# A change to a kernel

A Trainium2 kernel in Tile for eight cores. Each change is traced through the code before it is run; then its result is given, and at the end why.

## The inputs

From the reference program:

~~~python
D_MODEL = 1024
BATCH = 1
SEQ = 512
DEPTH = 1
CHUNK = 64
MIX_WIDTH = D_MODEL
POOL_WIDTH = MIX_WIDTH // 2
POOL_WINDOWS = (2, 4, 8, 16)
POOL_GROUPS = len(POOL_WINDOWS)
POOL_GROUP_DIM = POOL_WIDTH // POOL_GROUPS
ATTN_WIDTH = MIX_WIDTH - POOL_WIDTH
HEAD_DIM = 64
N_Q_HEADS = ATTN_WIDTH // HEAD_DIM
N_KV_HEADS = 2
GQA_GROUP = N_Q_HEADS // N_KV_HEADS
KV_WIDTH = N_KV_HEADS * HEAD_DIM
WINDOW = 128
WINDOW_CHUNKS = max(1, int(round(WINDOW / CHUNK)))
IN_WIDTH = POOL_WIDTH + ATTN_WIDTH + 2 * KV_WIDTH
PEER_HEADS = 8
PEER_NKEYS = 128
PEER_EXPERTS = PEER_NKEYS * PEER_NKEYS
PEER_TOPK = 16
PEER_QDIM = 256
PEER_HALF = PEER_QDIM // 2
PEER_TOKEN_BLOCK = 128
PLE_DIM = 256
LN_EPS = 1e-5
DEEPNORM_ALPHA = (2.0 * DEPTH) ** 0.25
DEEPNORM_BETA = (8.0 * DEPTH) ** -0.25
kernel_name = "hybrid_pool_swa_peer_deepnorm"
_drawn_inputs = setup_float32
def setup_float32(seed: int = 0) -> dict:
    key = jax.random.key(0)
    ks = jax.random.split(key, 24)
    f32 = jnp.float32
    D = D_MODEL
    nrm = lambda k, shape, sc: jax.random.normal(k, shape, f32) * sc
    return {
        "x": nrm(ks[0], (BATCH, SEQ, D), 1.0),
        "p": nrm(ks[1], (DEPTH, BATCH, SEQ, PLE_DIM), 1.0),
        "ln_in_g": 1.0 + nrm(ks[2], (D,), 0.02),
        "ln_in_b": nrm(ks[3], (D,), 0.02),
        "w_in": nrm(ks[4], (DEPTH, D, IN_WIDTH), D ** -0.5),
        "pool_w": nrm(ks[5], (DEPTH, POOL_GROUPS, POOL_GROUP_DIM, POOL_GROUP_DIM), POOL_GROUP_DIM ** -0.5),
        "pool_scale": 1.0 + nrm(ks[6], (DEPTH, POOL_WIDTH), 0.02),
        "attn_sinks": nrm(ks[7], (DEPTH, N_Q_HEADS), 0.5),
        "w_o": nrm(ks[8], (DEPTH, MIX_WIDTH, D), MIX_WIDTH ** -0.5 * DEEPNORM_BETA),
        "ln1_g": 1.0 + nrm(ks[9], (DEPTH, D), 0.02),
        "ln1_b": nrm(ks[10], (DEPTH, D), 0.02),
        "peer_wq": nrm(ks[11], (DEPTH, D, PEER_HEADS * PEER_QDIM), D ** -0.5),
        "peer_subkeys": nrm(ks[12], (DEPTH, PEER_HEADS, 2, PEER_NKEYS, PEER_HALF), PEER_HALF ** -0.5),
        "peer_u": nrm(ks[13], (DEPTH, PEER_EXPERTS, D), D ** -0.5),
        "peer_v": nrm(ks[14], (DEPTH, PEER_EXPERTS, D), DEEPNORM_BETA),
        "ple_w": nrm(ks[15], (DEPTH, PLE_DIM, D), PLE_DIM ** -0.5 * DEEPNORM_BETA),
        "ple_gate_w": nrm(ks[16], (DEPTH, D, D), D ** -0.5),
        "ple_gate_b": nrm(ks[17], (DEPTH, D), 0.01),
        "ln2_g": 1.0 + nrm(ks[18], (DEPTH, D), 0.02),
        "ln2_b": nrm(ks[19], (DEPTH, D), 0.02),
    }
def setup_float32(seed=0):
    import zlib
    import numpy as np
    out = dict(_drawn_inputs(seed))
    spreads = {}
    factors = {'pool_scale': 2.742,
     'attn_sinks': 18.644,
     'ple_gate_b': 57.938,
     'ln2_g': 8.472,
     'ln2_b': 8.285}
    for name, (base, spread) in spreads.items():
        noise = np.random.default_rng([zlib.crc32(name.encode()), seed]).standard_normal(out[name].shape)
        drawn = base * np.exp(spread * noise) if base else spread * noise
        out[name] = __import__('jax').numpy.asarray(drawn.astype(out[name].dtype))
    for name, factor in factors.items():
        out[name] = (out[name] * factor).astype(out[name].dtype)
    return out
def setup_inputs():
    return {k: jnp.asarray(v).astype(jnp.bfloat16) for k, v in setup_float32(0).items()}
~~~

## The kernel

This version passes the check below. Lines that stand in the diff are not repeated here, as marked.

~~~python
import ml_dtypes
import numpy as np
import concourse.bass as bass
from concourse import mybir
BF = mybir.dt.bfloat16
F32 = mybir.dt.float32
I32 = mybir.dt.int32
OP = mybir.AluOpType
AF = mybir.ActivationFunctionType
AX = mybir.AxisListType
CORES = ("core_a", "core_b", "hbm")
ALPHA = 2.0 ** 0.25
EPS = 1e-5
NC8 = 8
T = 64
D = 1024
CH = 4
TC = T // CH
def input_shard_spec():
    return {
        "p": (None, None, CORES, None),
        "peer_u": (None, CORES, None),
        "peer_v": (None, CORES, None),
    }
def _cands():
    c = [(0, j) for j in range(16)]
    c += [(i, j) for i in range(1, 4) for j in range(8)]
    c += [(i, j) for i in range(4, 8) for j in range(3)]
    c += [(i, 0) for i in range(8, 16)]
    return c
def _percore_consts():
    out = np.zeros((NC8, 128, 4 * 64 + 4 * 128), np.float32)
    q = np.arange(64)
    for c in range(NC8):
        for gi, w in enumerate((2, 4, 8, 16)):
            M = np.zeros((128, 64), np.float32)
            for t in range(64):
                gt = c * 64 + t
                cnt = min(gt + 1, w)
                for b in range(w):
                    if gt - b < 0:
                        continue
                    s = t - b
                    M[s if s >= 0 else 128 + s, t] += 1.0 / cnt
                M[t, t] -= 1.0
            out[c, :, gi * 64:(gi + 1) * 64] = M
        for j in range(4):
            for h2 in range(2):
                slope = 2.0 ** (-(2 * j + h2 + 1))
                own = -slope * np.abs(q[:, None] - np.arange(64)[None, :])
                halo = -slope * np.abs(q[:, None] - (np.arange(64)[None, :] - 64))
                if c == 0:
                    halo[:] = -1e30
                b0 = 256 + j * 128
                out[c, h2 * 64:(h2 + 1) * 64, b0:b0 + 64] = own
                out[c, h2 * 64:(h2 + 1) * 64, b0 + 64:b0 + 128] = halo
    return out.astype(ml_dtypes.bfloat16)
def kernel(tc, ins, outs):
# ... lines 59 to 79 stand in the diff
        a = ap.unsqueeze(axis)
        shp = list(a.shape)
        shp[axis] = n
# ... lines 83 to 118 stand in the diff
        snk = st([128, 4], BF, "snk")
# ... lines 120 to 176 stand in the diff
                cc.wait_inc(sem, inc, acquire=[dst])
            vps = tr([128, 36], BF)
            nc.tensor.transpose(vps[:], vrow[:], idb[0:36, 0:36])
            vec = st([128, 36], F32, "vec")
            nc.vector.tensor_copy(vec[:], vps[:])
            def ln_stats(src_halves, npart, name):
                stats = st([npart, 2, 6], F32, name + "_st")
                for i, s in enumerate(src_halves):
                    nc.vector.bn_stats(stats[:, i, :], s)
                mv = st([npart, 2], F32, name + "_mv")
                nc.vector.bn_aggr(mv[:], stats[:])
                rstd = st([npart, 1], F32, name + "_rs")
                nc.vector.tensor_scalar(rstd[:], mv[:, 1:2], EPS, None, OP.add)
# ... lines 190 to 196 stand in the diff
                nc.vector.tensor_scalar(y0[:, sl], xt[:, sl], mv[:, 0:1], rstd[:], OP.subtract, OP.mult)
# ... lines 198 to 217 stand in the diff
            kT = st([128, 2, 128], BF, "kT")
# ... lines 219 to 225 stand in the diff
            qTa = st([128, 4, 64], BF, "qTa")
            nc.scalar.mul(qTa[:], qps[:], 0.125)
            vps2 = mm((128, 128))
            for k in range(8):
# ... lines 230 to 236 stand in the diff
            nc.scalar.copy(usb[:], ups[:])
            sps = mm((128, 4, 128))
            for j in range(4):
                nc.tensor.matmul(sps[0:64, j, :], qTa[0:64, j, :], kT[0:64, j // 2, :], start=True, stop=True)
                nc.tensor.matmul(sps[64:128, j, :], qTa[64:128, j, :], kT[64:128, j // 2, :], start=True, stop=True)
            ssb = st([128, 4, 128], F32, "ssb", "eq0")
            nc.vector.tensor_tensor(ssb[:], sps[:], abias, OP.add)
            mx = st([128, 4], F32, "mx")
            nc.vector.tensor_reduce(mx[:], ssb[:], AX.X, OP.max)
            nc.vector.tensor_tensor(mx[:], mx[:], snk[:], OP.max)
            nmx = st([128, 4], F32, "nmx")
            nc.vector.tensor_scalar(nmx[:], mx[:], -1.0, None, OP.mult)
            sd = st([128, 4], F32, "sd")
            nc.vector.tensor_tensor(sd[:], snk[:], mx[:], OP.subtract)
            es = st([128, 4], F32, "es")
            nc.scalar.activation(es[:], sd[:], AF.Exp)
            ee = st([128, 4, 128], BF, "ee")
            esum = st([128, 4], F32, "esum")
            for j in range(4):
                nc.scalar.activation(ee[:, j, :], ssb[:, j, :], AF.Exp, bias=nmx[:, j:j + 1], accum_out=esum[:, j:j + 1])
            den = st([128, 4], F32, "den")
            nc.vector.tensor_tensor(den[:], esum[:], es[:], OP.add)
            rec = st([128, 4], F32, "rec")
            nc.vector.reciprocal(rec[:], den[:])
            pr = st([128, 4, 128], BF, "pr", "qT0")
            nc.vector.tensor_tensor(pr[:], ee[:], bc(rec[:], 2, 128), OP.mult)
            prps = tr([128, 4, 128], BF)
            for j in range(4):
# ... lines 265 to 272 stand in the diff
            nc.scalar.copy(mixT[:, 4:8, :], ops[:])
            dps = mm((128, 4, 64))
            for g in range(4):
                nc.tensor.matmul(dps[:, g, :], usb[:, g * 128:(g + 1) * 128], pm[:, g, :], start=True, stop=True)
            dT = st([128, 4, 64], BF, "dT")
            nc.scalar.copy(dT[:], dps[:])
            yps = mm((128, 4, 64))
            for g in range(4):
# ... lines 281 to 317 stand in the diff
                        nc.vector.tensor_scalar(h1T[:, kk, :], ps[:, kk, :], vec[:, 16 + kk:17 + kk], vec[:, 24 + kk:25 + kk], OP.mult, OP.add)
                    else:
                        nc.scalar.activation(h1T[:, kk, :], ps[:, kk, :], AF.Identity, scale=vec[:, 16 + kk:17 + kk], bias=vec[:, 24 + kk:25 + kk])
            exchange(h1a[:], h1T[:], sems[0], repeat="R p k t -> S p R k t")
# ... lines 322 to 327 stand in the diff
            for h4 in range(4):
                ps = mm((128, 4, 64))
                for m in range(4):
                    for k in range(8):
                        nc.tensor.matmul(ps[:, m, :], wq[h4][:, k, m // 2, (m % 2) * 128:(m % 2) * 128 + 128], h1T[:, k, :], start=(k == 0), stop=(k == 7))
                qT = st([128, 4, 64], F32, f"qT{h4}", f"qT{h4 % 2}")
                nc.scalar.copy(qT[:], ps[:])
                ss = mm((128, 2, 128))
                for hh in range(2):
                    for p_ in range(2):
                        nc.tensor.matmul(ss[hh * 64:hh * 64 + 64, p_, :], qT[:, hh * 2 + p_, :], skT[:, (hh * 4 + h4) * 2 + p_, :], start=True, stop=True)
                nc.vector.scalar_tensor_tensor(sE[:, h4].bitcast(I32), ss[:].bitcast(I32), -128, ki[:, 0:256].rearrange("p (a n) -> p a n", a=2), OP.bitwise_and, OP.bitwise_or)
                for p_ in range(2):
# ... lines 341 to 346 stand in the diff
            vb = v16[:, :, 1, :]
            nc.vector.tensor_tensor(cmb[:, :, 0:16], vb, va[:, :, 0:1].broadcast_to([128, 4, 16]), OP.add)
            nc.vector.tensor_tensor(cmb[:, :, 16:40].rearrange("p h (i j) -> p h i j", i=3), bc(vb[:, :, 0:8], 2, 3), bc(va[:, :, 1:4], 3, 8), OP.add)
            nc.vector.tensor_tensor(cmb[:, :, 40:52].rearrange("p h (i j) -> p h i j", i=4), bc(vb[:, :, 0:3], 2, 4), bc(va[:, :, 4:8], 3, 3), OP.add)
            nc.vector.tensor_tensor(cmb[:, :, 52:60], va[:, :, 8:16], vb[:, :, 0:1].broadcast_to([128, 4, 8]), OP.add)
            nc.vector.scalar_tensor_tensor(cmb[:].bitcast(I32), cmb[:].bitcast(I32), -256, bc(ki[:, 256:256 + NCAND], 1, 4), OP.bitwise_and, OP.bitwise_or)
            c16 = st([128, 4, 16], F32, "c16")
            for h4 in range(4):
                nc.vector.max(c16[:, h4, 0:8], cmb[:, h4, :])
                nc.vector.match_replace(cm2[:, h4, :], c16[:, h4, 0:8], cmb[:, h4, :], -3.0e38)
                nc.vector.max(c16[:, h4, 8:16], cm2[:, h4, :])
# ... lines 358 to 364 stand in the diff
            nc.vector.tensor_copy(sid[:].rearrange("p a b c -> p (a b c)"), sid_i[:])
            cij_i = st([128, 2, 64], I32, "cij_i")
            cflat = c16[:].rearrange("p a b -> p (a b)").bitcast(I32)
            nc.vector.tensor_scalar(cij_i[:, 0, :], cflat, 255, 4, OP.bitwise_and, OP.logical_shift_right)
            nc.vector.tensor_scalar(cij_i[:, 1, :], cflat, 15, None, OP.bitwise_and)
            cij = st([128, 2, 4, 16], BF, "cij")
            nc.vector.tensor_copy(cij[:].rearrange("p s a b -> p (s a b)"), cij_i[:].rearrange("p s a -> p (s a)"))
            tri = st([128, 3, 4, 16], BF, "tri")
            for s_ in range(2):
                eq = st([128, 4, 16, 16], BF, f"eq{s_}")
                nc.vector.tensor_tensor(eq[:], bc(cij[:, s_], 2, 16), bc(iot16, 1, 4), OP.is_equal)
                nc.vector.tensor_tensor(eq[:], eq[:], bc(sid[:, :, s_, :], 3, 16), OP.mult)
                for w in (8, 4, 2):
                    nc.vector.tensor_tensor(eq[:, :, 0:w, :], eq[:, :, 0:w, :], eq[:, :, w:2 * w, :], OP.add)
                nc.vector.tensor_tensor(tri[:, s_], eq[:, :, 0, :], eq[:, :, 1, :], OP.add)
            gs = st([128, 4], F32, "gs")
            nc.vector.tensor_reduce(gs[:], ge[:], AX.X, OP.add)
            gri = st([128, 4], F32, "gri")
            nc.vector.reciprocal(gri[:], gs[:])
            nc.vector.tensor_tensor(tri[:, 2], ge[:], bc(gri[:], 2, 16), OP.mult)
            tps = tr([128, 3, 64], BF)
            for s_ in range(3):
                for hh in range(2):
                    sl = slice(64 * hh, 64 * hh + 64)
# ... lines 389 to 401 stand in the diff
                tsl = slice(c * TC, c * TC + TC)
                nc.vector.tensor_tensor(oa, iotE[:], bc(prs[:, 0, tsl], 1, 128), OP.is_equal)
                nc.vector.tensor_tensor(ob, iotE[:], bc(prs[:, 1, tsl], 1, 128), OP.is_equal)
                nc.vector.tensor_tensor(ob, ob, bc(prs[:, 2, tsl], 1, 128), OP.mult)
                gsd = st([128, 128, TC], BF, f"gsd{c}", f"gsd{c % 2}")
                for q4 in range(TC // 4):
                    ps = mm((128, 4, 128))
                    for tt in range(4):
                        t_ = q4 * 4 + tt
# ... lines 411 to 416 stand in the diff
                nc.tensor.transpose(pps[:, k, :], ptok[:, k * 128:(k + 1) * 128], idb[0:64, 0:64])
            nc.vector.tensor_scalar(pT[:], pps[:], 0.5, None, OP.mult)
            gwv = ins["ple_gate_w"][0].rearrange("(k p) n -> p k n", p=128)
            gw = []
            for i in range(2):
                t_ = st([128, 4, D], BF, f"gw{i}", f"A{i}")
                nc.sync.dma_start(out=t_[:], in_=gwv[:, 4 * i:4 * i + 4, :])
                gw.append(t_)
            plw = st([128, 2, D], BF, "plw", "A2")
            nc.sync.dma_start(out=plw[:], in_=ins["ple_w"][0].rearrange("(k p) n -> p k n", p=128))
            fin = st([64, D], F32, "fin", "S2")
            sg = st([64, D], F32, "sg", "SE")
            for hf in range(2):
                sl = slice(hf * 512, hf * 512 + 512)
                gp = mm((64, 512))
                for k in range(8):
                    nc.tensor.matmul(gp[:], h1T[:, k, :], gw[k // 4][:, k % 4, sl], start=(k == 0), stop=False)
                nc.tensor.matmul(gp[:], ones1[:], gb[:, sl], start=False, stop=True)
                nc.scalar.activation(sg[:, sl], gp[:], AF.Tanh, scale=0.5)
                pp = mm((64, 512))
                for k in range(2):
# ... lines 438 to 449 stand in the diff
                    nc.vector.tensor_tensor(gsl, gsl, gr[c][:].rearrange("p r a t -> p a r t")[:, a4 * 4:a4 * 4 + 4], OP.mult)
# ... lines 451 to 476 stand in the diff
~~~

## The check

Each version is built for the chip and then run in the instruction-level simulator with its race detector on. The run must end, and the outputs must be finite and agree with the reference within bounds. A version can fail by a data race, a semaphore race, a deadlock, NaN or inf, wrong values, a read of memory that it has not written, or a refusal by the build. The simulator fills memory that was never written with NaN and refuses most reads of bytes that still belong to an earlier tile. Tile gives a tile its slot at its first write; tiles of one tag take their slots in the order in which the code first writes them, while other ready work may be reordered; a deadlock over slots is found when the kernel is built.

## Change 1, to the kernel above

~~~diff
--- before.py
+++ after.py
@@ -59,21 +59,21 @@
     nc = tc.nc
     out = outs[0]
     bf = ml_dtypes.bfloat16
-    sel = np.zeros((128, CH, 64), np.float32)
-    for c in range(CH):
-        for r in range(NC8):
-            for t in range(TC):
-                sel[r * TC + t, c, c * TC + t] = 1.0
+    selw = np.zeros((128, 135), np.float32)
+    for r in range(NC8):
+        for t in range(TC):
+            selw[r * TC + t, 8 * t + 7] = 1.0
     eye = np.eye(128, dtype=np.float32)
-    cb = np.concatenate([eye, sel.reshape(128, -1),
-                         np.broadcast_to(np.repeat(np.arange(16), 16)[None], (128, 256))], axis=1)
+    cb = np.concatenate([eye, selw, np.broadcast_to(np.repeat(np.arange(16), 16)[None], (128, 256))], axis=1)
+    pi = np.arange(128)
+    cf = np.concatenate([eye, (pi[:, None] // 8 == pi[None, :] // 8) * 0.125], axis=1).astype(np.float32)
     cands = _cands()
     NCAND = len(cands)
     ci = np.concatenate([np.tile(np.arange(128), 2), [16 * i + j for i, j in cands]])
     ci = np.broadcast_to(ci[None], (128, 256 + NCAND)).astype(np.int32)
     k_pc = nc.inline_tensor(_percore_consts(), name="k_pc")
     k_b = nc.inline_tensor(cb.astype(bf), name="k_b")
-    k_f = nc.inline_tensor(eye, name="k_f")
+    k_f = nc.inline_tensor(np.ascontiguousarray(cf), name="k_f")
     k_i = nc.inline_tensor(np.ascontiguousarray(ci), name="k_i")
     groups = [list(range(8))]
     def bc(ap, axis, n):
@@ -83,36 +83,42 @@
         return a.broadcast_to(shp)
     with (
         tc.sbuf_pool(name="sb", bufs=1) as sb,
-        tc.tile_pool(name="dr", bufs=1, space=bass.MemoryType.DRAM) as dr,
-        tc.psum_pool(name="mmp", bufs=6) as mmp,
+        tc.psum_pool(name="mmp", bufs=3) as mmp,
+        tc.psum_pool(name="bgp", bufs=3) as bgp,
         tc.psum_pool(name="trp", bufs=2) as trp,
     ):
         def st(shape, dt, name, tag=None):
             return sb.tile(shape, dt, name=name, tag=tag or name)
         def mm(shape=(128, 512), dt=F32):
             return mmp.tile(list(shape), dt, name="mm", tag="mm")
+        def big(shape=(128, 512), dt=F32):
+            return bgp.tile(list(shape), dt, name="big", tag="big")
         def tr(shape, dt):
             return trp.tile(list(shape), dt, name="tr", tag="tr")
         pid = nc.sync.partition_id()
         xt = st([128, D], BF, "xt", "X")
-        pc = st([128, 768], BF, "pc")
         x2 = ins["x"][0]
         nc.sync.dma_start(out=xt[0:64, :], in_=x2[bass.ds(pid * 64, 64), :])
         nc.sync.dma_start(out=xt[64:128, :], in_=x2[bass.ds(((pid + 7) % 8) * 64, 64), :])
-        idf = st([128, 128], F32, "idf")
-        nc.scalar.dma_start(out=idf[:], in_=k_f[:, :])
-        vrow = st([36, 128], BF, "vrow")
-        for n, (src, cnt) in enumerate([(ins["ln_in_g"][:], 8), (ins["ln_in_b"][:], 8), (ins["ln1_g"][0], 8), (ins["ln1_b"][0], 8), (ins["pool_scale"][0], 4)]):
-            nc.gpsimd.dma_start(out=vrow[8 * n:8 * n + cnt, :], in_=src.rearrange("(a p) -> a p", p=128))
-        kb = st([128, 128 + CH * 64 + 256], BF, "kb")
-        nc.scalar.dma_start(out=kb[:], in_=k_b[:, :])
-        idb = kb[:, 0:128]
-        selt = kb[:, 128:128 + CH * 64].rearrange("p (c t) -> p c t", c=CH)
-        iot16 = kb[:, 128 + CH * 64:].rearrange("p (i k) -> p i k", i=16)
         w_in = st([128, 8, 1280], BF, "w_in", "C0")
         wi = ins["w_in"][0].rearrange("(k p) n -> p k n", p=128)
-        nc.sync.dma_start(out=w_in[:, 0:4, :], in_=wi[:, 0:4, :])
-        nc.sync.dma_start(out=w_in[:, 4:8, :], in_=wi[:, 4:8, :])
+        nc.sync.dma_start(out=w_in[:, :, 512:1280], in_=wi[:, :, 512:1280])
+        nc.sync.dma_start(out=w_in[:, :, 0:512], in_=wi[:, :, 0:512])
+        vrow = st([36, 128], BF, "vrow")
+        vsrc = [(ins["ln_in_g"][:], 8), (ins["ln_in_b"][:], 8), (ins["ln1_g"][0], 8), (ins["ln1_b"][0], 8), (ins["pool_scale"][0], 4)]
+        for n, (src, cnt) in enumerate(vsrc):
+            eng = nc.scalar if n < 3 else nc.gpsimd
+            eng.dma_start(out=vrow[8 * n:8 * n + cnt, :], in_=src.rearrange("(a p) -> a p", p=128))
+        kb = st([128, 128 + 135 + 256], BF, "kb")
+        nc.scalar.dma_start(out=kb[:], in_=k_b[:, :])
+        kf = st([128, 256], F32, "kf")
+        nc.scalar.dma_start(out=kf[:], in_=k_f[:, :])
+        idf = kf[:, 0:128]
+        grp8 = kf[:, 128:256]
+        idb = kb[:, 0:128]
+        selw_t = kb[:, 128:263]
+        iot16 = kb[:, 263:].rearrange("p (i k) -> p i k", i=16)
+        pc = st([128, 768], BF, "pc")
         nc.sync.dma_start(out=pc[:], in_=k_pc[bass.ds(pid, 1), :, :].squeeze(0))
         pm = pc[:, 0:256].rearrange("p (g t) -> p g t", g=4)
         abias = pc[:, 256:768].rearrange("p (j k) -> p j k", j=4)
@@ -120,57 +126,28 @@
         sk2 = ins["attn_sinks"][0].rearrange("(m g) -> g m", g=2)
         nc.gpsimd.dma_start(out=snk[0:64, :], in_=sk2[0:1, :].squeeze(0).partition_broadcast(64))
         nc.gpsimd.dma_start(out=snk[64:128, :], in_=sk2[1:2, :].squeeze(0).partition_broadcast(64))
-        pw = st([128, 4, 128], BF, "pw")
-        nc.gpsimd.dma_start(out=pw[:], in_=ins["pool_w"][0].rearrange("g c d -> c g d"))
-        ki = st([128, 256 + NCAND], I32, "ki")
-        nc.gpsimd.dma_start(out=ki[:], in_=k_i[:, :])
         bcs = {}
         for nm, src in [("ln_in_g", ins["ln_in_g"][:]), ("ln_in_b", ins["ln_in_b"][:])]:
             t_ = st([64, D], BF, "bc_" + nm, "bc" + nm[-2:])
-            nc.gpsimd.dma_start(out=t_[:], in_=src.partition_broadcast(64))
+            nc.sync.dma_start(out=t_[:], in_=src.partition_broadcast(64))
             bcs[nm] = t_
+        pw = st([128, 4, 128], BF, "pw")
+        nc.sync.dma_start(out=pw[:], in_=ins["pool_w"][0].rearrange("g c d -> c g d"))
         w_o = st([128, 8, D], BF, "w_o", "C1")
         wo = ins["w_o"][0]
         nc.sync.dma_start(out=w_o[:, 0:4, :], in_=wo[0:512, :].rearrange("(k p) n -> p k n", p=128))
         nc.sync.dma_start(out=w_o[:, 4:8, :], in_=wo[512:1024, :].rearrange("(k p) n -> p k n", p=128))
-        uv = ins["peer_u"][0].rearrange("(a p) d -> p a d", p=128)
-        uraw = []
-        for i in range(4):
-            t_ = st([128, 4, D], BF, f"uraw{i}", f"A{i}")
-            nc.sync.dma_start(out=t_[:], in_=uv[:, 4 * i:4 * i + 4, :])
-            uraw.append(t_)
-        skr = st([128, 16, 128], BF, "skr", "S2")
-        nc.sync.dma_start(out=skr[:], in_=ins["peer_subkeys"][0].rearrange("h p n d -> n (h p) d"))
-        wqv = ins["peer_wq"][0].rearrange("(k p) (hh h c) -> p k hh h c", p=128, hh=2, h=4)
-        wq = []
-        for h2 in range(2):
-            t2 = st([128, 2, 8, 2, 256], BF, f"wq{h2}", f"B{h2}")
-            for h in range(2):
-                for hh in range(2):
-                    nc.sync.dma_start(out=t2[:, h, :, hh, :], in_=wqv[:, :, hh, h2 * 2 + h, :])
-                wq.append(t2[:, h])
-        vt = []
-        vv = ins["peer_v"][0].rearrange("(a p) d -> p a d", p=128)
-        for i in range(2):
-            t_ = st([128, 8, D], BF, f"vt{i}", f"C{i}")
-            for hf in range(2):
-                nc.sync.dma_start(out=t_[:, 4 * hf:4 * hf + 4, :], in_=vv[:, 8 * i + 4 * hf:8 * i + 4 * hf + 4, :])
-            vt.append(t_)
-        ptok = st([64, 256], BF, "ptok")
-        nc.gpsimd.dma_start(out=ptok[:], in_=ins["p"][0, 0])
-        gb = st([1, D], BF, "gb")
-        nc.gpsimd.dma_start(out=gb[:], in_=ins["ple_gate_b"][0].unsqueeze(0))
-        iotE = st([128, 128, TC], BF, "iotE")
-        nc.gpsimd.iota(iotE[:], pattern=[[1, 128], [0, TC]], base=0, channel_multiplier=0, allow_small_or_imprecise_dtypes=True)
         ones1 = st([1, 64], BF, "ones1")
         nc.vector.memset(ones1[:], 1.0)
         mhalf = st([128, 1], F32, "mhalf")
         nc.vector.memset(mhalf[:], -0.5)
+        econ = st([128, 64], F32, "econ")
+        nc.vector.memset(econ[:], float(np.e))
         h1a = st([128, NC8, 8, T], BF, "h1a")
         gr = [st([128, NC8, 16, TC], BF, f"gr{c}") for c in range(CH)]
         rr = [st([128, D], BF, f"rr{c}") for c in range(CH)]
-        fin_all = dr.tile([NC8, T, D], BF, name="fin_all")
-        with tc.collective(replica_groups=groups, shared_outs=[h1a[:], *[g[:] for g in gr], *[r[:] for r in rr], fin_all[:]], sems=2 + 2 * CH) as cc:
+        fo = [st([128, NC8, 128], BF, f"fo{c}") for c in range(CH)]
+        with tc.collective(replica_groups=groups, shared_outs=[h1a[:], *[g[:] for g in gr], *[r[:] for r in rr], *[f[:] for f in fo]], sems=1 + 3 * CH) as cc:
             sems = cc.sems
             def exchange(dst, src, sem, **kw):
                 inc = cc.remote_dma_broadcast_einops(dst, src, remote_sem=sem, **kw)
@@ -190,7 +167,7 @@
                 nc.gpsimd.tensor_tensor(rstd[:], rstd[:], mhalf[0:npart, :], OP.pow)
                 return mv, rstd
             mv, rstd = ln_stats([xt[:, 0:512], xt[:, 512:1024]], 128, "ln0")
-            y0 = st([128, D], F32, "y0", "Y")
+            y0 = st([128, D], F32, "y0", "A3")
             hT = st([128, 8, 128], BF, "hT", "eq1")
             for hf in range(2):
                 sl = slice(hf * 512, hf * 512 + 512)
@@ -198,20 +175,16 @@
                 ps = tr([128, 4, 128], F32)
                 for k in range(4):
                     kk = hf * 4 + k
-                    nc.tensor.transpose(ps[:, k, :], y0[:, kk * 128:(kk + 1) * 128], idf[:])
+                    nc.tensor.transpose(ps[:, k, :], y0[:, kk * 128:(kk + 1) * 128], idf)
                 for k in range(4):
                     kk = hf * 4 + k
                     if k % 2 == 0:
                         nc.vector.tensor_scalar(hT[:, kk, :], ps[:, k, :], vec[:, kk:kk + 1], vec[:, 8 + kk:9 + kk], OP.mult, OP.add)
                     else:
                         nc.scalar.activation(hT[:, kk, :], ps[:, k, :], AF.Identity, scale=vec[:, kk:kk + 1], bias=vec[:, 8 + kk:9 + kk])
-            hres = st([64, D], F32, "hres")
+            hres = st([64, D], F32, "hres", "B1")
             nc.gpsimd.tensor_tensor(hres[:], y0[0:64, :], bcs["ln_in_g"][:], OP.mult)
             nc.gpsimd.tensor_tensor(hres[:], hres[:], bcs["ln_in_b"][:], OP.add)
-            for nm, src in [("ln1_g", ins["ln1_g"][0]), ("ln1_b", ins["ln1_b"][0])]:
-                t_ = st([64, D], BF, "bc_" + nm, "bc" + nm[-2:])
-                nc.gpsimd.dma_start(out=t_[:], in_=src.partition_broadcast(64))
-                bcs[nm] = t_
             kps = mm((128, 128))
             for k in range(8):
                 nc.tensor.matmul(kps[:], w_in[:, k, 1024:1152], hT[:, k, :], start=(k == 0), stop=(k == 7))
@@ -219,7 +192,7 @@
             for g in range(2):
                 nc.scalar.copy(kT[0:64, g, :], kps[64 * g:64 * g + 64, :])
                 nc.vector.tensor_copy(kT[64:128, g, :], kps[64 * g:64 * g + 64, :])
-            qps = mm((128, 4, 64))
+            qps = big((128, 4, 64))
             for j in range(4):
                 for k in range(8):
                     nc.tensor.matmul(qps[:, j, :], w_in[:, k, 512 + j * 128:640 + j * 128], hT[:, k, 0:64], start=(k == 0), stop=(k == 7))
@@ -230,7 +203,7 @@
                 nc.tensor.matmul(vps2[:], hT[:, k, :], w_in[:, k, 1152:1280], start=(k == 0), stop=(k == 7))
             vsb = st([128, 128], BF, "vsb")
             nc.scalar.copy(vsb[:], vps2[:])
-            ups = mm()
+            ups = big()
             for k in range(8):
                 nc.tensor.matmul(ups[:], hT[:, k, :], w_in[:, k, 0:512], start=(k == 0), stop=(k == 7))
             usb = st([128, 512], BF, "usb")
@@ -265,8 +238,8 @@
                 nc.tensor.transpose(prps[:, j, :], pr[:, j, :], idb)
             prT = st([128, 4, 128], BF, "prT", "qT1")
             nc.vector.tensor_copy(prT[:], prps[:])
-            mixT = st([128, 8, 64], BF, "mixT")
-            ops = mm((128, 4, 64))
+            mixT = st([128, 8, 64], BF, "mixT", "B0")
+            ops = big((128, 4, 64))
             for g in range(2):
                 for h2 in range(2):
                     nc.tensor.matmul(ops[64 * h2:64 * h2 + 64, 2 * g:2 * g + 2, :], vsb[:, 64 * g:64 * g + 64], prT[:, 2 * g:2 * g + 2, 64 * h2:64 * h2 + 64], start=True, stop=True)
@@ -281,37 +254,43 @@
                 nc.tensor.matmul(yps[:, g, :], pw[:, g, :], dT[:, g, :], start=True, stop=True)
             for g in range(4):
                 nc.scalar.activation(mixT[:, g, :], yps[:, g, :], AF.Copy, scale=vec[:, 32 + g:33 + g])
-            for a in range(16):
-                ps = tr([128, 8, 128], BF)
-                for k in range(8):
-                    nc.tensor.transpose(ps[:, k, :], uraw[a // 4][:, a % 4, k * 128:(k + 1) * 128], idb)
-                if a % 2 == 0:
-                    nc.scalar.copy(uraw[a // 4][:, a % 4, :], ps[:].rearrange("p k e -> p (k e)"))
-                else:
-                    nc.vector.tensor_copy(uraw[a // 4][:, a % 4, :], ps[:].rearrange("p k e -> p (k e)"))
-            skT = st([128, 16, 128], F32, "skT")
-            for q4 in range(2):
-                ps = tr([128, 8, 128], BF)
-                for k in range(8):
-                    nc.tensor.transpose(ps[:, k, :], skr[:, q4 * 8 + k, :], idb)
-                nc.scalar.copy(skT[:, q4 * 8:q4 * 8 + 8, :], ps[:])
+            iotE = st([128, 128, TC], BF, "iotE")
+            nc.gpsimd.iota(iotE[:], pattern=[[1, 128], [0, TC]], base=0, channel_multiplier=0, allow_small_or_imprecise_dtypes=True)
+            uv = ins["peer_u"][0].rearrange("(a p) d -> p a d", p=128)
+            uraw = []
+            for i in range(4):
+                t_ = st([128, 4, D], BF, f"uraw{i}", f"A{i}")
+                nc.sync.dma_start(out=t_[:], in_=uv[:, 4 * i:4 * i + 4, :])
+                uraw.append(t_)
+            skr = st([128, 16, 128], BF, "skr", "S2")
+            nc.sync.dma_start(out=skr[:], in_=ins["peer_subkeys"][0].rearrange("h p n d -> n (h p) d"))
+            for nm, src in [("ln1_g", ins["ln1_g"][0]), ("ln1_b", ins["ln1_b"][0])]:
+                t_ = st([64, D], BF, "bc_" + nm, "bc" + nm[-2:])
+                nc.sync.dma_start(out=t_[:], in_=src.partition_broadcast(64))
+                bcs[nm] = t_
+            ki = st([128, 256 + NCAND], I32, "ki")
+            nc.sync.dma_start(out=ki[:], in_=k_i[:, :])
+            ptok = st([64, 256], BF, "ptok")
+            nc.sync.dma_start(out=ptok[:], in_=ins["p"][0, 0])
+            gb = st([1, D], BF, "gb")
+            nc.sync.dma_start(out=gb[:], in_=ins["ple_gate_b"][:, :])
             r1 = hres
             for hf in range(2):
-                ps = mm((64, 512))
+                ps = big((64, 512))
                 for k in range(8):
                     nc.tensor.matmul(ps[:], mixT[:, k, :], w_o[:, k, hf * 512:hf * 512 + 512], start=(k == 0), stop=(k == 7))
                 sl = slice(hf * 512, hf * 512 + 512)
                 nc.vector.scalar_tensor_tensor(r1[:, sl], hres[:, sl], ALPHA, ps[:], OP.mult, OP.add)
             mv1, rs1 = ln_stats([r1[:, 0:512], r1[:, 512:1024]], 64, "ln1")
             h1T = st([128, 8, T], BF, "h1T")
-            y1 = st([64, D], F32, "y1", "Y")
+            y1 = st([64, D], F32, "y1", "C0")
             ps = tr([128, 8, 64], F32)
             for hf in range(2):
                 sl = slice(hf * 512, hf * 512 + 512)
                 nc.vector.tensor_scalar(y1[:, sl], r1[:, sl], mv1[:, 0:1], rs1[:], OP.subtract, OP.mult)
                 for k in range(4):
                     kk = hf * 4 + k
-                    nc.tensor.transpose(ps[:, kk, :], y1[:, kk * 128:(kk + 1) * 128], idf[0:64, 0:64])
+                    nc.tensor.transpose(ps[:, kk, :], y1[:, kk * 128:(kk + 1) * 128], kf[0:64, 0:64])
                 for k in range(4):
                     kk = hf * 4 + k
                     if k % 2 == 0:
@@ -322,6 +301,31 @@
             h1r = st([64, D], F32, "h1r")
             nc.gpsimd.tensor_tensor(h1r[:], y1[:], bcs["ln1_g"][:], OP.mult)
             nc.gpsimd.tensor_tensor(h1r[:], h1r[:], bcs["ln1_b"][:], OP.add)
+            wqv = ins["peer_wq"][0].rearrange("(k p) (hh h c) -> p k hh h c", p=128, hh=2, h=4)
+            wqa = st([128, 8, 2, 256], BF, "wqa", "B0")
+            wqb = st([128, 3, 8, 2, 256], BF, "wqb", "B1")
+            wq = [wqa[:], wqb[:, 0], wqb[:, 1], wqb[:, 2]]
+            for h in range(4):
+                for hh in range(2):
+                    nc.sync.dma_start(out=wq[h][:, :, hh, :], in_=wqv[:, :, hh, h, :])
+            vv = ins["peer_v"][0].rearrange("(a p) d -> p a d", p=128)
+            vt01 = st([128, 8, D], BF, "vt01", "C0")
+            nc.sync.dma_start(out=vt01[:, 0:4], in_=vv[:, 0:4, :])
+            nc.sync.dma_start(out=vt01[:, 4:8], in_=vv[:, 4:8, :])
+            for a in range(16):
+                ps = tr([128, 8, 128], BF)
+                for k in range(8):
+                    nc.tensor.transpose(ps[:, k, :], uraw[a // 4][:, a % 4, k * 128:(k + 1) * 128], idb)
+                if a % 2 == 0:
+                    nc.scalar.copy(uraw[a // 4][:, a % 4, :], ps[:].rearrange("p k e -> p (k e)"))
+                else:
+                    nc.vector.tensor_copy(uraw[a // 4][:, a % 4, :], ps[:].rearrange("p k e -> p (k e)"))
+            skT = st([128, 16, 128], F32, "skT")
+            for q4 in range(2):
+                ps = tr([128, 8, 128], BF)
+                for k in range(8):
+                    nc.tensor.transpose(ps[:, k, :], skr[:, q4 * 8 + k, :], idb)
+                nc.scalar.copy(skT[:, q4 * 8:q4 * 8 + 8, :], ps[:])
             sE = st([128, 4, 2, 128], F32, "sE", "SE")
             s2 = st([128, 4, 2, 128], F32, "s2", "S2")
             v16 = st([128, 4, 2, 16], F32, "v16")
@@ -341,6 +345,14 @@
                     nc.vector.max(v16[:, h4, p_, 0:8], sE[:, h4, p_, :])
                     nc.vector.match_replace(s2[:, h4, p_, :], v16[:, h4, p_, 0:8], sE[:, h4, p_, :], -3.0e38)
                     nc.vector.max(v16[:, h4, p_, 8:16], s2[:, h4, p_, :])
+            vt2 = st([128, 4, D], BF, "vt2", "B0")
+            nc.sync.dma_start(out=vt2[:], in_=vv[:, 8:12, :])
+            late = st([128, 12288], BF, "late", "B1")
+            vt3 = late[:, 0:4096].rearrange("p (a d) -> p a d", a=4)
+            nc.sync.dma_start(out=vt3, in_=vv[:, 12:16, :])
+            oh = late[:, 4096:12288].rearrange("p (b s i t) -> p b s i t", b=2, s=2, t=TC)
+            def vrows(a):
+                return vt01[:, a] if a < 8 else (vt2[:, a - 8] if a < 12 else vt3[:, a - 12])
             cmb = st([128, 4, NCAND], F32, "cmb")
             cm2 = st([128, 4, NCAND], F32, "cm2")
             va = v16[:, :, 0, :]
@@ -358,7 +370,7 @@
             cd = st([128, 4, 16], F32, "cd")
             nc.vector.tensor_tensor(cd[:], c16[:], c16[:, :, 0:1].broadcast_to([128, 4, 16]), OP.subtract)
             ge = st([128, 4, 16], F32, "ge")
-            nc.scalar.activation(ge[:], cd[:], AF.Exp)
+            nc.gpsimd.tensor_tensor(ge[:].rearrange("p a b -> p (a b)"), econ[:], cd[:].rearrange("p a b -> p (a b)"), OP.pow)
             sid_i = st([128, 128], I32, "sid_i")
             nc.vector.tensor_scalar(sid_i[:], v16[:].rearrange("p a b c -> p (a b c)").bitcast(I32), 127, None, OP.bitwise_and)
             sid = st([128, 4, 2, 16], BF, "sid")
@@ -389,13 +401,6 @@
                     nc.tensor.transpose(tps[sl, s_, :], tri[sl, s_].rearrange("p a b -> p (a b)"), idb[sl, sl])
             prs = st([128, 3, 64], BF, "prs")
             nc.vector.tensor_copy(prs[:], tps[:])
-            ga = st([128, 16, CH, NC8, TC], BF, "ga", "B0")
-            for a in range(16):
-                ps = mm()
-                for k in range(8):
-                    nc.tensor.matmul(ps[:].rearrange("p (r t) -> p r t", r=8), uraw[a // 4][:, a % 4, k * 128:(k + 1) * 128], h1a[:, :, k, :], start=(k == 0), stop=(k == 7))
-                nc.scalar.activation(ga[:, a], ps[:].rearrange("p (r c t) -> p c r t", r=8, c=CH), AF.Gelu)
-            oh = st([128, 2, 2, 128, TC], BF, "oh", "B1")
             for c in range(CH):
                 oa = oh[:, c % 2, 0]
                 ob = oh[:, c % 2, 1]
@@ -411,6 +416,12 @@
                         nc.tensor.matmul(ps[:, tt, :], ob[:, :, t_], oa[:, :, t_], start=True, stop=True)
                     nc.scalar.copy(gsd[:, :, q4 * 4:q4 * 4 + 4], ps[:].rearrange("p t a -> p a t"))
                 exchange(gr[c][:], gsd[:], sems[1 + c], rearrange="R p (S a) t -> S p R a t")
+            ga = st([128, 16, CH, NC8, TC], BF, "ga", "C1")
+            for a in range(16):
+                ps = big()
+                for k in range(8):
+                    nc.tensor.matmul(ps[:].rearrange("p (r t) -> p r t", r=8), uraw[a // 4][:, a % 4, k * 128:(k + 1) * 128], h1a[:, :, k, :], start=(k == 0), stop=(k == 7))
+                nc.scalar.activation(ga[:, a], ps[:].rearrange("p (r c t) -> p c r t", r=8, c=CH), AF.Gelu)
             pT = st([128, 2, 64], BF, "pT")
             pps = tr([128, 2, 64], BF)
             for k in range(2):
@@ -438,12 +449,12 @@
                     nc.tensor.matmul(pp[:], pT[:, k, :], plw[:, k, sl], start=(k == 0), stop=(k == 1))
                 nc.vector.scalar_tensor_tensor(sg[:, sl], sg[:, sl], 1.0, pp[:], OP.add, OP.mult)
                 nc.vector.scalar_tensor_tensor(fin[:, sl], h1r[:, sl], ALPHA, sg[:, sl], OP.mult, OP.add)
-            bcg = {}
-            for nm, src in [("ln2_g", ins["ln2_g"][0]), ("ln2_b", ins["ln2_b"][0])]:
-                t_ = st([64, D], BF, "bc_" + nm, "bc" + nm[-2:])
-                nc.gpsimd.dma_start(out=t_[:], in_=src.partition_broadcast(64))
-                bcg[nm] = t_
-            fps = [mm((64, 512)), mm((64, 512))]
+            fin2 = st([128, CH, 128], F32, "fin2")
+            for c in range(CH):
+                nc.sync.dma_start(out=fin2[:, c, :], in_=fin[c * TC:c * TC + TC, :].rearrange("t (u n) -> t u n", u=8))
+            gb2 = st([128, 2, 128], BF, "gb2")
+            for n, nm in enumerate(("ln2_g", "ln2_b")):
+                nc.sync.dma_start(out=gb2[:, n, :], in_=ins[nm][0].partition_broadcast(TC).rearrange("t (u n) -> t u n", u=8))
             for c in range(CH):
                 for a4 in range(4):
                     gsl = ga[:, a4 * 4:a4 * 4 + 4, c]
@@ -451,26 +462,36 @@
                 rs = st([128, D], BF, f"rs{c}", f"eq{c % 2}")
                 for hf in range(2):
                     sl = slice(hf * 512, hf * 512 + 512)
-                    ps = mm()
+                    ps = big()
                     for a in range(16):
-                        nc.tensor.matmul(ps[:], ga[:, a, c].rearrange("p r t -> p (r t)"), vt[a // 8][:, a % 8, sl], start=(a == 0), stop=(a == 15))
+                        nc.tensor.matmul(ps[:], ga[:, a, c].rearrange("p r t -> p (r t)"), vrows(a)[:, sl], start=(a == 0), stop=(a == 15))
                     if hf == 0:
                         nc.scalar.copy(rs[:, sl], ps[:])
                     else:
                         nc.vector.tensor_copy(rs[:, sl], ps[:])
                 exchange(rr[c][:], rs[:], sems[1 + CH + c], rearrange="R (S t) f -> S (R t) f")
-                for hf in range(2):
-                    sl = slice(hf * 512, hf * 512 + 512)
-                    nc.tensor.matmul(fps[hf][:], selt[:, c, :], rr[c][:, sl], start=(c == 0), stop=(c == CH - 1))
-            for hf in range(2):
-                sl = slice(hf * 512, hf * 512 + 512)
-                nc.vector.tensor_tensor(fin[:, sl], fin[:, sl], fps[hf][:], OP.add)
-            mv2, rs2 = ln_stats([fin[:, 0:512], fin[:, 512:1024]], 64, "ln2")
-            ob_ = st([64, D], BF, "outb", "X")
-            for hf in range(2):
-                sl = slice(hf * 512, hf * 512 + 512)
-                nc.vector.tensor_scalar(fin[:, sl], fin[:, sl], mv2[:, 0:1], rs2[:], OP.subtract, OP.mult)
-                nc.vector.tensor_tensor(fin[:, sl], fin[:, sl], bcg["ln2_g"][:, sl], OP.mult)
-                nc.vector.tensor_tensor(ob_[:, sl], fin[:, sl], bcg["ln2_b"][:, sl], OP.add)
-            exchange(fin_all[:], ob_[:], sems[1 + 2 * CH], repeat="R t f -> S R t f")
-            nc.sync.dma_start(out=out[0].rearrange("(r t) f -> r t f", r=8), in_=fin_all[:])
+                fp = mm((128, 128))
+                for u in range(8):
+                    nc.tensor.matmul(fp[:], selw_t[:, 7 - u:135 - u], rr[c][:, u * 128:u * 128 + 128], start=(u == 0), stop=(u == 7))
+                w = st([128, 128], F32, f"w{c}", f"w{c % 2}")
+                nc.vector.tensor_tensor(w[:], fp[:], fin2[:, c, :], OP.add)
+                s6 = st([128, 6], F32, f"s6{c}", f"s6{c % 2}")
+                nc.vector.bn_stats(s6[:], w[:])
+                m2 = st([128, 2], F32, f"m2{c}", f"m2{c % 2}")
+                nc.vector.bn_aggr(m2[:], s6[:])
+                nc.vector.scalar_tensor_tensor(m2[:, 1:2], m2[:, 0:1], m2[:, 0:1], m2[:, 1:2], OP.mult, OP.add)
+                gp = mm((128, 2))
+                nc.tensor.matmul(gp[:], grp8, m2[:], start=True, stop=True)
+                ms = st([128, 2], F32, f"ms{c}", f"ms{c % 2}")
+                nc.vector.tensor_copy(ms[:], gp[:])
+                mm_ = st([128, 1], F32, f"mq{c}", f"mq{c % 2}")
+                nc.vector.tensor_tensor(mm_[:], ms[:, 0:1], ms[:, 0:1], OP.mult)
+                vr = st([128, 1], F32, f"vr{c}", f"vr{c % 2}")
+                nc.vector.scalar_tensor_tensor(vr[:], ms[:, 1:2], EPS, mm_[:], OP.add, OP.subtract)
+                nc.gpsimd.tensor_tensor(vr[:], vr[:], mhalf[:], OP.pow)
+                nc.vector.tensor_scalar(w[:], w[:], ms[:, 0:1], vr[:], OP.subtract, OP.mult)
+                nc.vector.tensor_tensor(w[:], w[:], gb2[:, 0, :], OP.mult)
+                ob_ = st([128, 128], BF, f"ob{c}", f"ob{c % 2}")
+                nc.vector.tensor_tensor(ob_[:], w[:], gb2[:, 1, :], OP.add)
+                exchange(fo[c][:], ob_[:], sems[1 + 2 * CH + c], repeat="R p n -> S p R n")
+                nc.sync.dma_start(out=out[0].rearrange("(r c t) (u n) -> c (t u) r n", r=8, c=CH, u=8)[c], in_=fo[c][:])
~~~

### Trace

1. Hunks in order.
 - Constants: `sel` becomes `selw` [128,135]; `k_f` grows to eye plus a 1/8 group matrix.
 - Pools: `dr` goes; PSUM becomes `mmp` 3, `bgp` 3, `trp` 2. Loads are reordered onto sync and scalar; `kb` is 519 wide; `kf` replaces `idf`.
 - uraw, skr, wq and vt loads move later. `econ`, `fo` x4 are added; `fin_all` goes; `sems=1 + 3 * CH`.
 - Tags: y0 to A3, hres to B1, mixT to B0, y1 to C0, wqa to B0, wqb to B1, vt01 to C0, vt2 to B0, `late` to B1, ga to C1.
 - `ge` moves to a GpSimd pow. The ga matmuls follow the gr exchanges.
 - Tail: `fin2` and `gb2`; per chunk, w, s6, m2, ms, mq, vr, ob, an exchange into `fo[c]` and an output DMA.

2. Does `selw` select the right rows? `selw[r * TC + t, 8 * t + 7] = 1.0` has last column 8*15+7=127, inside 135. For u=0 the slice is 7:135, for u=3 it is 4:132, for u=7 it is 0:128, each 128 wide. Column m is one when m+7-u = 8t+7, so m = 8t+u. Output row 8t+u therefore sums `rr[r*16+t, u*128+n]` over r. `kb` has 128+135+256=519 columns; `kb[:, 263:]` leaves 256, which splits 16 by 16. The bf16 start at byte 526 is a multiple of 2, so alignment holds.

3. Do `fin2` and `gb2` match that layout? `fin[c * TC:c * TC + TC, :].rearrange("t (u n) -> t u n", u=8)` yields 16 x 8 x 128 elements, in order (t,u,n); the destination `fin2[:, c, :]` is 128 x 128, so partition 8t+u receives row t, block u. Counts are 16384 on both sides. The Trainium skill's DMA page picks the engine count from each side's own slowest dimension, and the source's later steps stay inside a partition row. Whether the builder accepts differing dims is not shown by these lines. `gb2` has the same layout; dtypes match, so no cast is asked of HWDGE.

4. Is the new layernorm right? bn_aggr gives mean and variance of 128 values. `scalar_tensor_tensor(m2[:, 1:2], m2[:, 0:1], m2[:, 0:1], m2[:, 1:2], OP.mult, OP.add)` makes mean squared plus variance. `grp8` averages the eight partitions with the same p//8, one token's blocks. Then `ms1 + EPS - mean²`, to the power -0.5. The matmul writes PSUM, VectorE copies it out, and GpSimd touches only `vr` and `mhalf` in SBUF. Arithmetic and operand memories agree with a 1024-wide layernorm.

5. Output mapping: `"(r c t) (u n) -> c (t u) r n"` at [c] is 128 x 8 x 128; t steps 1024 and u steps 128, so (t u) merges to one step. `fo[c]` is [128,8,128]. Semaphore indices: 0; 1..4; 5..8; 9..12, which is 13 = 1+12. Each exchange has its own semaphore.

6. `ge` as `econ ** cd`: econ is [128,64] of e, set by memset before use; cd is 4*16=64 flat and at most 0, so values lie in (0,1]. This equals the exp it replaces.

7. Can slot order lock? A3: y0, then uraw3 after the transposes and the hres multiply. B1: hres, read as r1 until y1; then wqb; then `late` after the last qT matmul. B0: mixT, wqa, vt2. C0: w_in, y1, vt01. C1: w_o, ga. On sync, the ln1 broadcasts stand before the wq and vt01 loads, and vt01 needs y1 released by h1r, which needs those broadcasts; they wait only on hres. `ki` also precedes the wq loads and feeds the scoring. No cycle appears. `vrows` maps a=0..7 to vt01, 8..11 to vt2, 12..15 to vt3, so every row is loaded. `oh` takes elements 4096:12288 of `late`, 2*2*128*16=8192, disjoint from vt3.

8. PSUM: 3+3+2=8 banks. The largest tiles are 2048 bytes (`(128,512)` F32, tr [128,8,64] F32). Each `big`/`mm` tile is evacuated before the third later one is needed. The two `gp` tiles have different shapes under one tag, which only takes the maximum.

9. SBUF growth: is there room? Removed: Y 4096, hres 4096, mixT 1024, ln2 statistics 128. Added: fo 8192, fin2 2048, gb2 512, w 1024, ob 512, five small pairs 320, kf +512, econ 256, less 224 on padded kb. Net +3808. The sum has to be formed, at 32-byte padding per partition, one slot per tag.
 - X 2048, C0 20480, vrow 256, kb 1056, kf 1024, pc 1536, snk 32, two bc 4096, pw 1024, C1 16384: 47936.
 - ones1 128, mhalf 32, econ 256, h1a 8192, gr 16384, rr 8192, fo 8192: 89312.
 - vec 160, ln0 128, A0..A3 32768, eq0 and eq1 4096, B0 8192, B1 24576: 159232.
 - kT 512, qTa 512, vsb 256, usb 1024, seven small 224, ee 1024, qT0 and qT1 2048, dT 512: 165344.
 - iotE 4096, S2 4096, ki 1280, ptok 512, gb 2048, ln1 128, h1T 1024, h1r 4096, skT 8192, SE 4096: 194912.
 - v16 512, cmb and cm2 1920, c16, cd, ge 768, sid_i 512, sid 256, cij_i 512, cij 256, tri 384, gs and gri 64, prs 384: 200480.
 - gsd 8192, pT 256, fin2 2048, gb2 512, w 1024, small pairs 320, ob 512: 213344.

10. The Trainium skill's SBUF page gives 224 KiB active less 16 KiB of DMA scratch: 229376-16384 = 212992. The total 213344 exceeds it by 352 bytes. The version before stands near 209536 and fits, which agrees with its passing. Is 32-byte padding what tips it? Without padding, about 606 bytes fall away, giving 212738, which would fit by 254. The padding of small tiles therefore decides, and the limit is given as approximate; anything the collective itself reserves would only add.

11. Weighing. Layout, statistics, semaphore indices, slot order and engine operands close on the printed lines. The riskiest access apart from space is the reshaping `fin2` DMA, closed by its equal element order. What stays open is space: four `fo` tiles, `fin2` and the tail tiles carry the padded sum past 208 KiB by a few hundred bytes. The forecast is a refusal at allocation, with a pass nearly as likely because the margin is thinner than the precision of the stated limit.

Verdict before the run: the build refuses it (chance of passing: 48 in 100).

### Result

The version was refused by the build.

~~~text
ValueError: Not enough space for pool "sb" with 208.34375 kb per partition, max_allocated=0 in MemoryType.SB. There was 207.8740234375 kb per partition left
Pool allocated at kernel.py:100
~~~

## Trying a fix

Steps 9 and 10 found it: 208.34375 kb is the step's 213344 bytes, against 207.8740234375 kb left, so 481 bytes must go. `gb2`, 512 bytes, can reuse the slot of `ee`, 1024 bytes, whose last reader is the product into `pr`.

~~~diff
--- before.py
+++ after.py
@@ -453,5 +453,5 @@
             for c in range(CH):
                 nc.sync.dma_start(out=fin2[:, c, :], in_=fin[c * TC:c * TC + TC, :].rearrange("t (u n) -> t u n", u=8))
-            gb2 = st([128, 2, 128], BF, "gb2")
+            gb2 = st([128, 2, 128], BF, "gb2", "ee")
             for n, nm in enumerate(("ln2_g", "ln2_b")):
                 nc.sync.dma_start(out=gb2[:, n, :], in_=ins[nm][0].partition_broadcast(TC).rearrange("t (u n) -> t u n", u=8))
~~~

The pool falls to 212832 bytes, 207.84375 kb, under the stated limit by about 31 bytes. The `ee` slot keeps its size, and the `gb2` loads wait only for attention work finished far earlier in the data flow, so no cycle over slots arises. What weighs against a pass is a fault that the space refusal hid, such as the regrouping `fin2` loads or the new order of the weight loads. Chance of passing: 77 in 100.

The patched version passed the check.

The run confirms that 512 bytes fewer are enough and that none of the faults the forecast feared was hidden behind the refusal; the patched version was not run on a chip. The patch cures the overflow. It gives up only early loading of `gb2`, which now waits for the readers of `ee`. The slot of `usb`, 1024 bytes and last read for `dps`, would hold `gb2` too.

## Why change 1 failed

The deciding rule is the allocator's check in the message: with `bufs=1`, one slot per tag, at the largest tile of that tag and padded to 32 bytes per partition, is kept for the whole kernel. Tags and shapes come from the code. Before the change the pool took 209536 bytes and had 3327 to spare; the growth of 3808 used that up.

On a chip. The build refuses this version, so no program exists and nothing reaches a chip.

The trace in hindsight. The forecast was right. Step 9 decided it: its sum of 213344 bytes is exactly the message's 208.34375 kb, and its net growth of 3808 recounts.

Step 10 is false in its limit and margins. "212992" should be 212863, the message's figure, so "exceeds it by 352 bytes" is 481. With the unpadded sum of 212738, "would fit by 254" becomes 125, so padding still tips it. The Trainium skill's SBUF page gives 208 KiB only as approximate; the message leaves 129 bytes less, and does not say why.

The result settles the doubt of step 11 about space. The patched version, which differs only in the tag of `gb2`, also settles step 3's doubt whether the builder takes the reshaping `fin2` DMA.

To carry over. When a change adds persistent tiles to a one-buffer SBUF pool that is nearly full, add every tag's largest tile with its 32-byte padding, count a one-partition tile at its full row bytes, and treat 208 KiB as a limit that may be slightly lower.
